# A change to a kernel

A Trainium2 kernel in Tile. Each change is traced through the code before it is run; then its result is given, and at the end why.

## The reference

~~~python
import numpy as np
def setup_inputs():
    return {
        "x": np.random.randn(8192, 8192).astype(np.float32),
    }
def reference(x: np.ndarray) -> np.ndarray:
    return np.linalg.norm(x, ord=np.inf, axis=1)
import numpy as _np_drawn
_drawn = setup_inputs
def setup_inputs():
    _np_drawn.random.seed(28297910)
    return _drawn()
~~~

## The kernel

This version passes the check below.

~~~python
from contextlib import ExitStack
import concourse.bass as bass
import concourse.tile as tile
from concourse import mybir
from concourse.masks import make_identity
from concourse._compat import with_exitstack
P = 128
FP32 = mybir.dt.float32
MAX = mybir.AluOpType.max
HEAD = 4
PAIRS = 28
PIECES = (
    [[8192]] * HEAD
    + [[16384]] * 23
    + [[8192, 8192], [7232, 9152], [6720, 9664], [8640, 7744], [5568, 5568, 5248]]
    + [[4480, 3712], [3392, 1920, 2880], [2752, 1600, 2048, 1792]]
    + [[1792, 1664, 1472, 1280, 1088, 896]]
)
RING = 3 * 16384
CUT = 48
K = 4
@with_exitstack
def kernel_body(
    ctx: ExitStack,
    tc: tile.TileContext,
    x: bass.AP,
    out: bass.AP,
):
    nc = tc.nc
    n_rows, n_cols = x.shape
    R = n_rows // P
    assert R == 64 and n_cols == 8192
    X_ONE = 2 * PAIRS
    single = ctx.enter_context(tc.tile_pool(name="single", bufs=1))
    psum_pool = ctx.enter_context(tc.tile_pool(name="psum", bufs=1, space=bass.MemoryType.PSUM))
    ring = single.tile([P, RING], FP32)
    res = single.tile([P, R - 1], FP32)
    part = single.tile([P, R - 1 - CUT, K], FP32)
    nc.gpsimd.memset(part, 0.0)
    ident = single.tile([P, P], FP32)
    make_identity(nc, ident)
    n_last = len(PIECES[-1]) - 1
    w_last = PIECES[-1][-1]
    last = single.tile([P, w_last + n_last], FP32)
    fin = single.tile([P, 1], FP32)
    def absmax(dst, src):
        nc.vector.tensor_reduce(
            out=dst, in_=src, axis=mybir.AxisListType.X, op=MAX, apply_absolute_value=True,
        )
    def singles_out():
        n = R - 1 - X_ONE
        ps = psum_pool.tile([n, P], FP32, name="ps_singles")
        sb = single.tile([n, P], FP32, name="sb_singles")
        nc.tensor.transpose(ps, res[:, X_ONE:], ident)
        nc.scalar.copy(sb, ps)
        nc.scalar.dma_start(
            out=out[X_ONE * P : (R - 1) * P].rearrange("(r p) -> r p", p=P), in_=sb
        )
    def pairs_out():
        sb = single.tile([PAIRS, P, 2], FP32, name="sb_pairs")
        both = res[:, :X_ONE].rearrange("p (g r) -> p g r", r=2)
        for r in range(2):
            ps = psum_pool.tile([PAIRS, P], FP32, name=f"ps_pairs{r}")
            nc.tensor.transpose(ps, both[:, :, r], ident)
            nc.scalar.copy(sb[:, :, r], ps)
        nc.scalar.dma_start(
            out=out[: X_ONE * P].rearrange("(g p r) -> g p r", p=P, r=2), in_=sb
        )
    at = 0
    next_pair, next_one = 0, X_ONE
    for u, widths in enumerate(PIECES):
        k = sum(widths) // n_cols
        if k == 2:
            row, next_pair = next_pair, next_pair + 2
        else:
            row, next_one = next_one, next_one + 1
        src = x[row * P : (row + k) * P].rearrange("(p r) m -> p (r m)", r=k)
        off = 0
        n_part = {}
        for h, w in enumerate(widths):
            final = u == len(PIECES) - 1 and h == n_last
            if final:
                buf = last[:, :w]
            else:
                if at + w > RING:
                    at = 0
                buf = ring[:, at : at + w]
                at += w
            nc.sync.dma_start(out=buf, in_=src[:, off : off + w])
            if final:
                absmax(fin[:, :1], last)
                break
            s = 0
            while s < w:
                r = row + (off + s) // n_cols
                left = n_cols - (off + s) % n_cols
                c = (w - s) // n_cols if left == n_cols else 0
                if c and r + c <= CUT:
                    absmax(
                        res[:, r : r + c],
                        buf[:, s : s + c * n_cols].rearrange("p (c m) -> p c m", m=n_cols),
                    )
                    s += c * n_cols
                    continue
                e = min(w, s + left)
                i = n_part.get(r, 0)
                n_part[r] = i + 1
                if r == R - 1:
                    absmax(last[:, w_last + i : w_last + i + 1], buf[:, s:e])
                else:
                    absmax(part[:, r - CUT, i : i + 1], buf[:, s:e])
                s = e
            off += w
        if u == len(PIECES) - 2:
            nc.vector.tensor_reduce(
                out=res[:, CUT:], in_=part, axis=mybir.AxisListType.X, op=MAX,
            )
            pairs_out()
            singles_out()
    fin_ps = psum_pool.tile([1, P], FP32)
    fin_sb = single.tile([1, P], FP32)
    nc.tensor.transpose(fin_ps, fin, ident)
    nc.vector.tensor_copy(out=fin_sb, in_=fin_ps)
    nc.sync.dma_start(out=out[(R - 1) * P :].rearrange("(r p) -> r p", p=P), in_=fin_sb)
_INS = ['x']
_OUTS = [((8192,), 'float32')]
def kernel(**inputs):
    import numpy as _np
    import concourse.bacc as _bacc
    import concourse.tile as _tile
    from concourse import mybir as _mybir
    from concourse.bass_utils import run_bass_kernel_spmd as _run
    nc = _bacc.Bacc("TRN2", target_bir_lowering=False, num_devices=1)
    arrays, args = {}, []
    for name in _INS:
        a = _np.ascontiguousarray(inputs[name])
        if a.dtype.kind in "iu":
            a = a.astype(_np.int64)
        arrays[f"in_{name}_dram"] = a
        args.append(nc.dram_tensor(f"in_{name}_dram", a.shape, _mybir.dt.from_np(a.dtype), kind="ExternalInput").ap())
    for i, (shape, dtype) in enumerate(_OUTS):
        dt = _mybir.dt.from_np(_np.dtype(dtype))
        args.append(nc.dram_tensor(f"out_{i}_dram", shape, dt, kind="ExternalOutput").ap())
    with _tile.TileContext(nc) as tc:
        kernel_body(tc, *args)
    r = _run(nc, [arrays], core_ids=[0])
    got = tuple(r.results[0][f"out_{i}_dram"] for i in range(len(_OUTS)))
    return got[0]
~~~

## The check

Each version is built for the chip and then run in the instruction-level simulator with its race detector on. The run must end, and the outputs must be finite and agree with the reference within bounds. A version can fail by a data race, a semaphore race, a deadlock, NaN or inf, wrong values, a read of memory that it has not written, or a refusal by the build. The simulator fills memory that was never written with NaN and refuses most reads of bytes that still belong to an earlier tile. Tile gives a tile its slot at its first write; tiles of one tag take their slots in the order in which the code first writes them, while other ready work may be reordered; a deadlock over slots is found when the kernel is built.

## Change 1, to the kernel above

~~~diff
--- before.py
+++ after.py
@@ -2,7 +2,6 @@
 import concourse.bass as bass
 import concourse.tile as tile
 from concourse import mybir
-from concourse.masks import make_identity
 from concourse._compat import with_exitstack
 P = 128
 FP32 = mybir.dt.float32
@@ -19,6 +18,7 @@
 RING = 3 * 16384
 CUT = 48
 K = 4
+LANES = 24
 @with_exitstack
 def kernel_body(
     ctx: ExitStack,
@@ -31,64 +31,91 @@
     R = n_rows // P
     assert R == 64 and n_cols == 8192
     X_ONE = 2 * PAIRS
+    n_ones = R - 1 - X_ONE
     single = ctx.enter_context(tc.tile_pool(name="single", bufs=1))
     psum_pool = ctx.enter_context(tc.tile_pool(name="psum", bufs=1, space=bass.MemoryType.PSUM))
     ring = single.tile([P, RING], FP32)
     res = single.tile([P, R - 1], FP32)
     part = single.tile([P, R - 1 - CUT, K], FP32)
-    nc.gpsimd.memset(part, 0.0)
     ident = single.tile([P, P], FP32)
-    make_identity(nc, ident)
     n_last = len(PIECES[-1]) - 1
     w_last = PIECES[-1][-1]
     last = single.tile([P, w_last + n_last], FP32)
     fin = single.tile([P, 1], FP32)
-    def absmax(dst, src):
-        nc.vector.tensor_reduce(
-            out=dst, in_=src, axis=mybir.AxisListType.X, op=MAX, apply_absolute_value=True,
-        )
-    def singles_out():
-        n = R - 1 - X_ONE
-        ps = psum_pool.tile([n, P], FP32, name="ps_singles")
-        sb = single.tile([n, P], FP32, name="sb_singles")
-        nc.tensor.transpose(ps, res[:, X_ONE:], ident)
-        nc.scalar.copy(sb, ps)
-        nc.scalar.dma_start(
-            out=out[X_ONE * P : (R - 1) * P].rearrange("(r p) -> r p", p=P), in_=sb
-        )
-    def pairs_out():
-        sb = single.tile([PAIRS, P, 2], FP32, name="sb_pairs")
-        both = res[:, :X_ONE].rearrange("p (g r) -> p g r", r=2)
-        for r in range(2):
-            ps = psum_pool.tile([PAIRS, P], FP32, name=f"ps_pairs{r}")
-            nc.tensor.transpose(ps, both[:, :, r], ident)
-            nc.scalar.copy(sb[:, :, r], ps)
-        nc.scalar.dma_start(
-            out=out[: X_ONE * P].rearrange("(g p r) -> g p r", p=P, r=2), in_=sb
-        )
+    fin_sb = single.tile([1, P], FP32)
+    sb_ones = single.tile([n_ones, P], FP32)
+    sb_pairs = single.tile([PAIRS, P, 2], FP32)
+    ps_ones = psum_pool.tile([n_ones, P], FP32)
+    ps_pairs = [psum_pool.tile([PAIRS, P], FP32, name=f"ps_pairs{r}") for r in range(2)]
+    fin_ps = psum_pool.tile([1, P], FP32)
+    landed = [tc.alloc_semaphore(f"landed{i}") for i in range(LANES)]
+    reduced = tc.alloc_semaphore("reduced")
+    ready = tc.alloc_semaphore("ready")
+    turned = tc.alloc_semaphore("turned")
+    copied = tc.alloc_semaphore("copied")
+    stored = tc.alloc_semaphore("stored")
+    loads = []
     at = 0
     next_pair, next_one = 0, X_ONE
-    for u, widths in enumerate(PIECES):
+    for widths in PIECES:
         k = sum(widths) // n_cols
         if k == 2:
             row, next_pair = next_pair, next_pair + 2
         else:
             row, next_one = next_one, next_one + 1
-        src = x[row * P : (row + k) * P].rearrange("(p r) m -> p (r m)", r=k)
         off = 0
+        for w in widths:
+            if at + w > RING:
+                at = 0
+            loads.append((row, off, w, k, at))
+            at += w
+            off += w
+    n_loads = len(loads)
+    joined_before = n_loads - len(PIECES[-1])
+    with tc.tile_critical():
+        nc.gpsimd.memset(part, 0.0)
+        nc.gpsimd.memset(ident, 0.0)
+        nc.gpsimd.drain()
+        nc.gpsimd.affine_select(
+            out=ident, in_=ident, compare_op=mybir.AluOpType.not_equal, fill=1.0, base=0,
+            pattern=[[-1, P]], channel_multiplier=1,
+        ).then_inc(ready)
+        count = 0
+        done_at = []
+        def dve(ins):
+            nonlocal count
+            count += 1
+            return ins.then_inc(reduced)
+        def absmax(dst, src):
+            return dve(nc.vector.tensor_reduce(
+                out=dst, in_=src, axis=mybir.AxisListType.X, op=MAX, apply_absolute_value=True,
+            ))
         n_part = {}
-        for h, w in enumerate(widths):
-            final = u == len(PIECES) - 1 and h == n_last
+        for i, (row, off, w, k, at) in enumerate(loads):
+            final = i == n_loads - 1
+            buf = last[:, :w] if final else ring[:, at : at + w]
+            src = x[row * P : (row + k) * P].rearrange("(p r) m -> p (r m)", r=k)
+            load = nc.sync.dma_start(out=buf, in_=src[:, off : off + w])
+            load.then_inc(landed[i % LANES], 16)
+            if not final:
+                over = [
+                    j for j in range(i)
+                    if loads[j][4] < at + w and at < loads[j][4] + loads[j][2]
+                ]
+                if over:
+                    load._wait_ge(reduced, done_at[over[-1]])
+            def first(ins):
+                ins._wait_ge(landed[i % LANES], 16 * (i // LANES + 1))
+            if i == joined_before:
+                nc.vector.wait_ge(ready, 1)
+                nc.vector.wait_ge(reduced, count)
+                dve(nc.vector.tensor_reduce(
+                    out=res[:, CUT:], in_=part, axis=mybir.AxisListType.X, op=MAX,
+                ))
+                joined = count
             if final:
-                buf = last[:, :w]
-            else:
-                if at + w > RING:
-                    at = 0
-                buf = ring[:, at : at + w]
-                at += w
-            nc.sync.dma_start(out=buf, in_=src[:, off : off + w])
-            if final:
-                absmax(fin[:, :1], last)
+                nc.vector.wait_ge(reduced, count)
+                first(absmax(fin[:, :1], last))
                 break
             s = 0
             while s < w:
@@ -96,32 +123,43 @@
                 left = n_cols - (off + s) % n_cols
                 c = (w - s) // n_cols if left == n_cols else 0
                 if c and r + c <= CUT:
-                    absmax(
+                    e = s + c * n_cols
+                    red = absmax(
                         res[:, r : r + c],
-                        buf[:, s : s + c * n_cols].rearrange("p (c m) -> p c m", m=n_cols),
+                        buf[:, s:e].rearrange("p (c m) -> p c m", m=n_cols),
                     )
-                    s += c * n_cols
-                    continue
-                e = min(w, s + left)
-                i = n_part.get(r, 0)
-                n_part[r] = i + 1
-                if r == R - 1:
-                    absmax(last[:, w_last + i : w_last + i + 1], buf[:, s:e])
                 else:
-                    absmax(part[:, r - CUT, i : i + 1], buf[:, s:e])
+                    e = min(w, s + left)
+                    h = n_part.get(r, 0)
+                    n_part[r] = h + 1
+                    if r == R - 1:
+                        red = absmax(last[:, w_last + h : w_last + h + 1], buf[:, s:e])
+                    else:
+                        red = absmax(part[:, r - CUT, h : h + 1], buf[:, s:e])
+                if s == 0:
+                    first(red)
                 s = e
-            off += w
-        if u == len(PIECES) - 2:
-            nc.vector.tensor_reduce(
-                out=res[:, CUT:], in_=part, axis=mybir.AxisListType.X, op=MAX,
-            )
-            pairs_out()
-            singles_out()
-    fin_ps = psum_pool.tile([1, P], FP32)
-    fin_sb = single.tile([1, P], FP32)
-    nc.tensor.transpose(fin_ps, fin, ident)
-    nc.vector.tensor_copy(out=fin_sb, in_=fin_ps)
-    nc.sync.dma_start(out=out[(R - 1) * P :].rearrange("(r p) -> r p", p=P), in_=fin_sb)
+            done_at.append(count)
+        nc.tensor.wait_ge(ready, 1)
+        nc.tensor.wait_ge(reduced, joined)
+        both = res[:, :X_ONE].rearrange("p (g r) -> p g r", r=2)
+        for r in range(2):
+            nc.tensor.transpose(ps_pairs[r], both[:, :, r], ident).then_inc(turned)
+            nc.scalar.copy(sb_pairs[:, :, r], ps_pairs[r])._wait_ge(turned, r + 1).then_inc(copied)
+        nc.tensor.transpose(ps_ones, res[:, X_ONE:], ident).then_inc(turned)
+        nc.scalar.copy(sb_ones, ps_ones)._wait_ge(turned, 3).then_inc(copied)
+        nc.scalar.dma_start(
+            out=out[: X_ONE * P].rearrange("(g p r) -> g p r", p=P, r=2), in_=sb_pairs
+        )._wait_ge(copied, 2).then_inc(stored, 16)
+        nc.scalar.dma_start(
+            out=out[X_ONE * P : (R - 1) * P].rearrange("(r p) -> r p", p=P), in_=sb_ones
+        )._wait_ge(copied, 3).then_inc(stored, 16)
+        nc.tensor.transpose(fin_ps, fin, ident)._wait_ge(reduced, count).then_inc(turned)
+        nc.vector.tensor_copy(out=fin_sb, in_=fin_ps)._wait_ge(turned, 4).then_inc(copied)
+        nc.sync.dma_start(
+            out=out[(R - 1) * P :].rearrange("(r p) -> r p", p=P), in_=fin_sb
+        )._wait_ge(copied, 4).then_inc(stored, 16)
+        nc.sync.wait_ge(stored, 48)
 _INS = ['x']
 _OUTS = [((8192,), 'float32')]
 def kernel(**inputs):
~~~

### Trace

1. The diff in order.
   - Imports and `LANES = 24`: `make_identity` is dropped.
   - Tiles: `fin_sb`, `sb_ones`, `sb_pairs`, `ps_ones`, `ps_pairs`, `fin_ps` are declared up front. Tile's automatic ordering gives way to `landed[24]`, `reduced`, `ready`, `turned`, `copied`, `stored`.
   - Planning loop: builds `loads` as (row, off, w, k, at).
   - Critical section: GpSimd memsets and `affine_select`, then sync loads with ring waits, then DVE reductions carrying `first` on `landed`.
   - Join: `part` is reduced into `res[:, CUT:]` at `i == joined_before`.
   - Tail: PE transposes, ACT and DVE copies, three stores, and `wait_ge(stored, 48)`.

2. Load plan. Pieces: 4 + 23 + (2+2+2+2+3) + (2+3+4) + 6 = 53 loads, so `joined_before` is 47. Offsets: loads 0-3 at 0, 8192, 16384, 24576; load 4 at 32768, 5 at 0, 6 at 16384, and so on to load 26 at 0. Load 27 is at 16384, 29 at 32768, 31 at 0, 33 at 16384, 38 at 0, 43 at 16384, 47 at 24576, and 51 ends at 31872. Load 52 goes to `last`. All offsets stay inside 49152.

3. Does a ring load overwrite bytes still being read? `over[-1]` is the latest overlapping load. Load 5 (0..16384) overlaps 0 and 1 and waits for `done_at[1]`. Load 24 (16384..32768) waits for `done_at[21]`. Load 33 (16384..25024) touches 27 and 28 and waits for `done_at[28]`. Load 47 (24576..26368) touches 33 and 34 and waits for `done_at[34]`. DVE is strict FIFO per the Trainium skill's PSUM page, and `reduced` is raised only by DVE, so a value names a prefix of reductions. The WAR question closes on `load._wait_ge(reduced, done_at[over[-1]])`.

4. Can two loads in flight share a lane? The Trainium skill's DMA page warns that two DMAs in flight on one semaphore can fill each other's count. Lane 0 holds loads 0, 24, 48. Load 24 issues after `done_at[21]`, past the reduction of load 0. Load 48 (26368..28032) issues after `done_at[34]`, past load 24. Load 52 shares lane 4 with load 28 and has no wait of its own, but follows load 51 on sync, which waits for `done_at[34]`. `16 * (i // LANES + 1)` gives 16, 32, 48. Lanes close.

5. Who writes `part`, and in what order? GpSimd issues `nc.gpsimd.memset(part, 0.0)` over all 60 columns. DVE writes `part[:, r - CUT, h : h + 1]` for rows from 48 up. When does the first such write come? Load 0 is a head single: `X_ONE` is 56, so r = 56, c = 1, and `r + c <= CUT` is 57 <= 48, false. The else branch runs `absmax(part[:, 8, 0:1], ...)` as the very first reduction. Its only wait is `landed[0] >= 16`, raised by a sync DMA that waits for nothing.

6. Does any line put the memset before that write? GpSimd announces its work only through `.then_inc(ready)` on the `affine_select`, a later GpSimd compute instruction, so that covers the memset too. DVE's only wait for it is `nc.vector.wait_ge(ready, 1)` under `if i == joined_before`, at load 47. Loads 0-3 (rows 56-59) have already written `part[:, 8..11, 0]`, and loads 29-46 the rows from 48 up. The critical section holds both sides, and its hand-written semaphores contain no other edge from GpSimd to DVE. The removed Tile ordering supplied that edge. So the memset and the reductions are two unordered writes to the same bytes; a late memset would also erase a row maximum. In time the memset is short and a load costs about 2 µs, so the values probably survive, but nothing orders them.

7. The rest of the join. `nc.vector.wait_ge(reduced, count)` before the `part` reduction closes the same-engine read. Rows have at most four pieces (row 62 uses 2752, 1600, 2048, 1792), within K. Unused columns hold zeros, covered by `ready`. `last` gets columns 896..900 from five reductions, and `fin` waits on `reduced` and lane 4. These close.

8. Identity: the memset of `ident`, then `drain`, then an in-place `affine_select`; the drain separates the Q7 cores' work. PE waits for `ready`, so `ident` is complete before the transposes.

9. PSUM tail. Four tiles lie in separate banks. PE completes in order, so `turned` 1, 2, 3, 4 names each transpose, and each copy waits for its own. `res` is covered by `wait_ge(reduced, joined)`, and `fin` by `count`. No bank conflict here.

10. Does `copied` name its producers? ACT raises it three times, and DVE once after `turned >= 4`. The ACT stores wait for 2 and 3. The DVE copy is not ordered after the ACT copies: `turned` at 4 says only that PE finished. So ACT copy 0 plus the DVE copy can meet `copied >= 2` while the second pair copy is outstanding. This is a second fault, a semaphore that different increments can satisfy. The sync store's wait for 4 needs all of them and is sound. `stored` at 48 needs all three stores.

11. Weighing. No cycle appears: waits go back to earlier loads, and the tail goes PE, copies, stores. Operands look legal: GpSimd touches SBUF only, and PSUM is written in fp32. Two faults stand. The memset of `part` against load 0's reduction is unordered on every schedule and is reached at the first reduction. The `copied` ambiguity lies at the end of the run. The forecast is a data race on `part`, with the semaphore race as the next candidate.

Verdict before the run: it fails with a data race (chance of passing: 5 in 100).

### Result

The version failed with a data race.

~~~text
RaceCondition: Single-core race (core 0)
WRITE(part_63) without proper synchronization with prior op WRITE(part_63) which is Pool instruction #5, but this WRITE is only synchronized with Pool instructions through #4.
Prior Instruction I-76 :  PL Memset out=[dt.float32@part_63_set:[[60, 128], [1, 60]]] mode=Const constant=0 
Current Instruction I-83 : DVE TensorReduce wait:S[landed0]>=16 out=[dt.float32@part_63_set+32:[[60, 128], [1, 1]]] in=[dt.float32@ring_61_set:[[49152, 128], [1, 8192]]] op=AluOpType.max axis=AxisListType.X apply_absolute_value=True  update:S[reduced]++1
~~~

## Trying a fix

Step 6 found it: I-76 is the Pool memset of `part`, #5, and I-83 the DVE reduction into element 32, row 56, waiting only for `landed0`. DVE needs `ready` before its first reduction, not at the join. Step 10's early `copied` count is mended with its own semaphore.

~~~diff
--- before.py
+++ after.py
@@ -54,4 +54,5 @@
     turned = tc.alloc_semaphore("turned")
     copied = tc.alloc_semaphore("copied")
+    fin_copied = tc.alloc_semaphore("fin_copied")
     stored = tc.alloc_semaphore("stored")
     loads = []
@@ -81,4 +82,5 @@
             pattern=[[-1, P]], channel_multiplier=1,
         ).then_inc(ready)
+        nc.vector.wait_ge(ready, 1)
         count = 0
         done_at = []
@@ -108,5 +110,4 @@
                 ins._wait_ge(landed[i % LANES], 16 * (i // LANES + 1))
             if i == joined_before:
-                nc.vector.wait_ge(ready, 1)
                 nc.vector.wait_ge(reduced, count)
                 dve(nc.vector.tensor_reduce(
@@ -156,8 +157,8 @@
         )._wait_ge(copied, 3).then_inc(stored, 16)
         nc.tensor.transpose(fin_ps, fin, ident)._wait_ge(reduced, count).then_inc(turned)
-        nc.vector.tensor_copy(out=fin_sb, in_=fin_ps)._wait_ge(turned, 4).then_inc(copied)
+        nc.vector.tensor_copy(out=fin_sb, in_=fin_ps)._wait_ge(turned, 4).then_inc(fin_copied)
         nc.sync.dma_start(
             out=out[(R - 1) * P :].rearrange("(r p) -> r p", p=P), in_=fin_sb
-        )._wait_ge(copied, 4).then_inc(stored, 16)
+        )._wait_ge(fin_copied, 1).then_inc(stored, 16)
         nc.sync.wait_ge(stored, 48)
 _INS = ['x']
~~~

DVE passes `ready` before any write to `part`, and the increment on the later `affine_select` covers the memset. GpSimd waits for nothing, so no cycle arises. `copied` is now raised by ACT alone, in order, and `fin_copied` once by DVE. One semaphore is added, and no tile. The remaining risk is a fault that the first reduction hid, in the ring waits, the lanes or the tail; recounting them shows none. Chance of passing: 87 in 100.

The patched version passed the check.

The run confirms the moved wait: with `ready` ahead of the first reduction, the race on `part` is gone, and no ring, lane or tail fault shows in the check (the patched version was not run on a chip). The patch cures the fault. It gives up one overlap: `ready` also covers the build of `ident`, which the first reductions do not need. The `fin_copied` hunk was not tested alone, so it is not proven.

## Why change 1 failed

The deciding rule comes from the Trainium skill's architecture page: the engines run in parallel and synchronize only through semaphores. Before the change the memset of `part` stood outside any critical section, where Tile tracked the write and ordered the reductions behind it.

On a chip a late memset would erase a maximum; load 0 moves 4 MiB, so timing likely hides it (not run).

The trace in hindsight. The forecast was right, by the real cause. Steps 5 and 6 decided it.

One false figure, step 6: "a load costs about 2 µs". That is only the fixed part. Load 0 is 128*8192*4 bytes, 4 MiB, so the fit of 2 µs plus bytes/436e3 gives about 11.6 µs. The step's conclusion stands.

The recount of offsets, lanes, `done_at` indices and pieces agrees with the trace.

Step 10's second fault, the DVE increment of `copied`, was not reached in the failing run. The patched version lacks it: the DVE copy raises `fin_copied`, so only ACT's three copies raise `copied`. No run had that fault without the first one, so no message confirms it. The patched version keeps step 8's `drain`, and the check accepts the memset of `part` as coming before `ready`.

To carry over. When a kernel moves from Tile's ordering into a critical section with hand-written semaphores, find, for each buffer that is zeroed at the start, the first read or write of it by every other engine, and check that a wait, or a chain of waits, orders it after the end of the memset, not only that the final reader waits.
